# A change to a kernel

A Trainium2 kernel in Tile for eight cores. Each change is traced through the code before it is run; then its result is given, and at the end why.

## The inputs

From the reference program:

~~~python
D_MODEL = 1024
BATCH = 1
SEQ = 2048
DEPTH = 1
GRID_W = 64
CTX_LEN = 256
D_MIX = D_MODEL
D_CONF = D_MIX // 4
D_SC = D_MIX // 4
GLA_HEADS = 4
GLA_DK = D_MIX // 4 // GLA_HEADS
GLA_DV = D_MIX // 2 // GLA_HEADS
GLA_RANK = 16
GLA_TAU = 16.0
GLA_CHUNK = 32
CONF_K = 31
SC_K = 3
N_EXPERTS = 16
EC_FACTOR = 2
D_EXPERT = D_MODEL
EPS = 1e-6
CONF_IN = 2 * D_CONF
GLA_QK = GLA_HEADS * GLA_DK
GLA_V = GLA_HEADS * GLA_DV
SC_IN = 3 * D_SC
OFF_Q = CONF_IN
OFF_K = OFF_Q + GLA_QK
OFF_V = OFF_K + GLA_QK
OFF_AF = OFF_V + GLA_V
OFF_AB = OFF_AF + GLA_RANK
OFF_R = OFF_AB + GLA_RANK
OFF_SC = OFF_R + GLA_V
D_IN = OFF_SC + SC_IN
SPLITS = [OFF_Q, OFF_K, OFF_V, OFF_AF, OFF_AB, OFF_R, OFF_SC]
kernel_name = 'hybrid_conformer_gla_shortconv_ec_moe_dit'
~~~

The reference program's inputs, by name, type and shape, before any split over the cores:

~~~text
x: bfloat16 [1, 2048, 1024]
c: bfloat16 [1, 1024]
ctx: bfloat16 [1, 256, 1024]
c_ctx: bfloat16 [1024]
ada_w: bfloat16 [1, 1024, 6144]
ada_b: bfloat16 [1, 6144]
norm1_w: bfloat16 [1, 1024]
norm2_w: bfloat16 [1, 1024]
w_in: bfloat16 [1, 1024, 2848]
conf_dw_w: bfloat16 [1, 31, 256]
conf_dw_b: bfloat16 [1, 256]
conf_ln_w: bfloat16 [1, 256]
conf_ln_b: bfloat16 [1, 256]
gla_wa_f: bfloat16 [1, 16, 256]
gla_ba_f: bfloat16 [1, 256]
gla_wa_b: bfloat16 [1, 16, 256]
gla_ba_b: bfloat16 [1, 256]
gla_gn_w: bfloat16 [1, 512]
sc_w: bfloat16 [1, 3, 256]
sc_b: bfloat16 [1, 256]
w_out: bfloat16 [1, 1024, 1024]
router_w: bfloat16 [1, 1024, 16]
exp_w1: bfloat16 [1, 16, 1024, 1024]
exp_w3: bfloat16 [1, 16, 1024, 1024]
exp_w2: bfloat16 [1, 16, 1024, 1024]
final_norm_w: bfloat16 [1024]
~~~

## The kernel

This version passes the check below. Parts that the changes do not touch are left out, as marked.

~~~python
import numpy as np
import ml_dtypes
import concourse.bass as bass
from concourse import mybir
from concourse.libnrt import PhysicalAddress, get_dma_mask_from_physical, logical_to_physical_core_id
BF = mybir.dt.bfloat16
F16 = mybir.dt.float16
F32 = mybir.dt.float32
I32 = mybir.dt.int32
U32 = mybir.dt.uint32
A = mybir.AluOpType
AF = mybir.ActivationFunctionType
AX = mybir.AxisListType
P = 128
D = 1024
KT = 8
SEQ = 2048
TOK = 256
CAP = 256
WIN = 64
HW = WIN // 16
OVF = CAP - WIN
EPS = 1e-6
GROUPS = [list(range(8))]
O_Q, O_K, O_V, O_AF, O_R, O_SC, D_IN = 512, 768, 1024, 1536, 1568, 2080, 2848
def input_shard_spec():
    ax = ("core_a", "core_b", "hbm")
    return {
        "ada_w": (None, None, ax),
        "exp_w1": (None, ax, None, None),
        "exp_w3": (None, ax, None, None),
        "exp_w2": (None, ax, None, None),
    }
def _pid_table():
    rows = np.zeros((8, 170), np.float32)
    for r in range(8):
# ... lines 37 to 57 left out
    return rows
def _mask34():
    m = np.zeros((8, 96), np.float32)
    for r in range(8):
        f, b = float(r < 4), float(r >= 4)
        m[r, 0:16] = f
        m[r, 16:32] = b
        m[r, 32] = f
        m[r, 33] = b
        m[r, 64:96] = m[r, 0:32]
    return m
def kernel(tc, ins, outs):
    nc = tc.nc
    V, S, G, T, SY = nc.vector, nc.scalar, nc.gpsimd, nc.tensor, nc.sync
# ... lines 72 to 74 left out
    eye = np.eye(P, dtype=np.float32)
# ... lines 76 to 79 left out
    cb = np.concatenate([eye, wd, trl, blk, np.tile(np.arange(256)[None, :], (P, 1))], 1).astype(bf)
# ... lines 81 to 105 left out
    modr = nc.dram_tensor("modr", [24, P], F32)
    h2_all = nc.dram_tensor("h2_all", [SEQ, D], F16)
    ysend = [nc.dram_tensor("ysend%d" % e, [8 * WIN, D if e == 0 else D // 2], BF) for e in range(3)]
    ovf = [nc.dram_tensor("ovf%d" % e, [8 * OVF, D], BF) for e in range(2)]
    ovr = [nc.dram_tensor("ovr%d" % e, [8 * OVF, D], BF) for e in range(2)]
    def allgather(dst, src, pattern, local=False):
        with tc.collective(replica_groups=GROUPS, shared_outs=[dst], sems=1) as cc:
            (rv,) = cc.sems
            inc = cc.remote_dma_broadcast_einops(dst, src, remote_sem=rv, repeat=pattern)
            cc.wait_inc(rv, inc, acquire=[dst])
    def alltoall(dst, src, pattern):
        with tc.collective(replica_groups=GROUPS, shared_outs=[dst], sems=1) as cc:
            (rv,) = cc.sems
            inc = cc.remote_dma_broadcast_einops(dst, src, remote_sem=rv, rearrange=pattern)
            cc.wait_inc(rv, inc, acquire=[dst])
    with tc.sbuf_pool(name="const", bufs=1) as cp, tc.sbuf_pool(name="big", bufs=1) as wp, \
            tc.sbuf_pool(name="keep", bufs=1) as kp:
        cbt = cp.tile([P, 4 * P + 256], BF, name="cbt")
# ... lines 124 to 128 left out
        par = cp.tile([P, P], BF, name="par")
        par2 = cp.tile([P, P], BF, name="par2")
        pidt = cp.tile([P, 170], F32, name="pidt")
        ltm = cp.tile([P, 2 * P], I32, name="ltm")
        cft = cp.tile([P, 8], F32, name="cft")
        selt = cp.tile([6, P + 2], BF, name="selt")
        tvt = cp.tile([P, 16, 3], BF, name="tvt")
        d0t = cp.tile([P, 64], F32, name="d0t")
        ones2 = cp.tile([P, 256], BF, name="ones2")
        ones = ones2[:, 0:P]
        onef = cp.tile([P, P], F32, name="onef")
        eps = cp.tile([P, 1], F32, name="eps")
        one1 = cp.tile([P, 1], F32, name="one1")
        epso = cp.tile([P, 1], F32, name="epso")
        zrow = cp.tile([P, D], BF, name="zrow")
        dum = cp.tile([P, 1], F32, name="dum")
        M5b = kp.tile([P, D], F32, name="M5b")
        FNb = kp.tile([P, D], BF, name="FNb")
        rw = kp.tile([P, KT, 16], BF, name="rw")
        with tc.sbuf_pool(name="mix", bufs=1) as mp, tc.psum_pool(name="ps1", bufs=1) as pp:
            def ps():
                return pp.tile([P, 512], F32, name="mm", tag="mm", bufs=4)
            def pstr(dt=F16):
                return pp.tile([P, 1024], dt, name="tr", tag="tr", bufs=2)
            tc_ms = tc.manual_schedule(engines={mybir.EngineType.PE, mybir.EngineType.Activation, mybir.EngineType.DVE, mybir.EngineType.SP, mybir.EngineType.Pool})
            tc_ms.__enter__()
            adat = wp.tile([P, KT, 768], BF, name="adat", offset=49152)
            xt = mp.tile([P, 2, D], BF, name="xt", tag="t_sc")
            xh = mp.tile([2, D], BF, name="xh", tag="t_xh")
            cx = mp.tile([P, 2, D], BF, name="cx", tag="t_cx")
            xsrc = ins["x"][0]
            winA = wp.tile([P, KT, 1056], BF, name="winA", offset=0)
# ... lines 161 to 182 left out
            wap = mp.tile([96, 4, P], BF, name="wap")
            wac = mp.tile([96, 64], BF, name="wac")
            wac2 = mp.tile([96, 2, 64], BF, name="wac2")
            m34 = mp.tile([96, 1], F32, name="m34")
            aT = mp.tile([96, 512], F16, name="aT")
            Pp = mp.tile([P, 5, 257], F32, name="Pp")
# ... lines 189 to 203 left out
            parT = cp.tile([P, P], F32, name="parT")
            idf16 = cp.tile([P, P], F16, name="idf16")
            idf32 = cp.tile([P, P], F32, name="idf32")
            ss = mp.tile([P, 5], F32, name="ss")
# ... lines 208 to 211 left out
            sT = mp.tile([P, 16], F32, name="sT")
            S.activation(out=sT[:], in_=parT[:, 0:16], func=AF.Silu)
            S.preload_act_table_set("natural_log_exp_and_others")
            shl = mp.tile([P, 4, 8], BF, name="shl")
# ... lines 216 to 226 left out
            msb = mp.tile([P, 6, 2], F32, name="msb")
            mtmp = mp.tile([P, 6, 2], F32, name="mtmp")
# ... lines 229 to 231 left out
            mall = cp.tile([P, 8, 6, 2], F32, name="mall")
            allgather(mall[:], msb[:], "R p q c -> S p R q c")
            winC = wp.tile([P, KT, 512], BF, name="winC", offset=16896)
            winR = wp.tile([P, KT, 512], BF, name="winR", offset=25088)
            winS = wp.tile([P, KT, 768], BF, name="winS", offset=33280)
            wck = mp.tile([P, KT, 2, 64], BF, name="wck", tag="t_wck")
            wcv = mp.tile([P, KT, P], BF, name="wcv", tag="t_wcv")
# ... lines 239 to 262 left out
            xT = kp.tile([P, KT, 258], BF, name="xT", tag="xT")
            rs = mp.tile([P, 5], F32, name="rs")
            junk = wp.tile([P, D], BF, name="junk", offset=71680)
            junk2 = wp.tile([P, D], BF, name="junk2", offset=73728)
# ... lines 267 to 270 left out
            S.activation(out=rs[:, 0:3], in_=rs[:, 0:3], func=AF.Exp, scale=-0.5)
            def xtrans(k2):
                t = pstr(BF)
                for u in range(2):
                    k = 2 * k2 + u
                    for i in range(2):
                        T.transpose(t[:, u * 258 + i * P:u * 258 + (i + 1) * P], xt[:, i, k * P:(k + 1) * P], ident)
                    T.transpose(t[:, u * 258 + 256:u * 258 + 258], xh[0:2, k * P:(k + 1) * P], ident[0:2, 0:2])
                o_ = xT[:, 2 * k2:2 * k2 + 2, :].rearrange("p a n -> p (a n)")
                if k2 < 2:
                    S.activation(out=o_, in_=t[:, 0:516], func=AF.Copy)
                else:
                    V.tensor_copy(o_, t[:, 0:516])
# ... lines 284 to 291 left out
            dgr = wp.tile([P, 2, 3, P], BF, name="dgr", offset=65536 + 4096)
# ... lines 293 to 296 left out
            rsb = mp.tile([P, 1024], F32, name="rsb", tag="tB")
# ... lines 298 to 305 left out
            ssc = mp.tile([P, 2], F32, name="ssc")
            S.activation(out=junk[:], in_=cx[:, 0, :], func=AF.Square, accum_out=ssc[:, 0:1])
            xrt = mp.tile([P, KT * 258], F32, name="xr", tag="tX")
            xr = xrt[:].rearrange("p (k n) -> p k n", k=KT)
            def xrm(E, k2):
                E.tensor_tensor(out=xr[:, 2 * k2:2 * k2 + 2, :], in0=xT[:, 2 * k2:2 * k2 + 2, :], in1=rsb[:, 0:258].unsqueeze(1).to_broadcast([P, 2, 258]), op=A.mult)
            xrm(G, 1)
            xrm(V, 0)
            mod = cp.tile([P, 48, 2], F32, name="mod")
            V.tensor_tensor(out=mod[:], in0=mall[:].rearrange("p r q c -> p (r q) c"),
                            in1=parT[:, 32:80].unsqueeze(2).to_broadcast([P, 48, 2]), op=A.add)
            g1 = cp.tile([P, 8, 2], F32, name="g1")
            V.scalar_tensor_tensor(out=g1[:], in0=mod[:, 8:16, :], scalar=1.0,
                                   in1=parT[:, 16:24].unsqueeze(2).to_broadcast([P, 8, 2]), op0=A.add, op1=A.mult)
            xrm(G, 3)
            xrm(V, 2)
            cxn = wp.tile([P, 2, D], F16, name="cxn", offset=65536)
# ... lines 323 to 325 left out
            hT = mp.tile([P, 2, KT, 258], F16, name="hT")
            hcT = mp.tile([P, KT, 256], F16, name="hcT", tag="t_hc")
            hxt = mp.tile([P, 1024], F32, name="hxt", tag="tC")
            for k in range(KT):
                hx = hxt[:, (k % 3) * 260:(k % 3) * 260 + 258]
                S.activation(out=hx, in_=xr[:, k, :], func=AF.Identity, scale=g1[:, k, 0:1], bias=mod[:, k, 0:1])
                if k == 2:
# ... lines 333 to 335 left out
                V.tensor_copy(hT[:, 0, k, :], hx)
                V.tensor_tensor(out=hT[:, 1, k, :], in0=hx, in1=hT[:, 0, k, :], op=A.subtract)
            for i in range(2):
                G.tensor_scalar(out=cxn[:, i, :], in0=cx[:, i, :], scalar1=ssc[:, i:i + 1], scalar2=None, op0=A.mult)
            def proj(o_, w_, cols, n=256):
                for k in range(2 * KT):
                    T.matmul(o_, lhsT=w_[:, k // 2, cols], rhs=hT[:, k % 2, k // 2, 0:n], start=(k == 0), stop=(k == 2 * KT - 1))
            pa = ps()
            proj(pa[0:32, 0:256], winA, slice(O_AF - O_Q, O_AF - O_Q + 32))
            pq0 = ps()
            for i in range(2):
                proj(pq0[:, i * 256:(i + 1) * 256], winA, slice(256 * i, 256 * i + P))
            V.tensor_copy(aT[0:32, 0:256], pa[0:32, 0:256])
            V.tensor_tensor(out=aT[64:96, 0:256], in0=pa[0:32, 0:256], in1=aT[0:32, 0:256], op=A.subtract)
            lea = wp.tile([P, 5, 256], F32, name="lea", offset=57088)
            pz4 = pp.tile([P, 4, 256], F32, name="pz4", tag="oT", bufs=1)
            for dp in range(4):
                T.matmul(pz4[:, dp, :], lhsT=wap[:, dp, :], rhs=aT[:, 0:256], start=True, stop=True)
            qf = mp.tile([P, 2, 256], F32, name="qf")
            kf = mp.tile([P, 2, 256], F32, name="kf")
            qk16 = mp.tile([P, 2, 2, 256], F16, name="qk16")
            q16, k16 = qk16[:, 0, :, :], qk16[:, 1, :, :]
            def qkout(pr, pq_, pk_):
                S.activation(out=qf[:, pr, :], in_=pq_, func=AF.Copy, scale=0.125 / 64)
                S.activation(out=kf[:, pr, :], in_=pk_, func=AF.Copy)
                V.tensor_copy(qk16[:, 0, pr, :], qf[:, pr, :])
                V.tensor_copy(qk16[:, 1, pr, :], kf[:, pr, :])
# ... lines 363 to 367 left out
            for k4 in range(2):
# ... lines 369 to 372 left out
                ctt.append(t)
            def scan(dp, zsrc):
                V.scalar_tensor_tensor(out=lea[:, dp, :], in0=zsrc, scalar=0.0, in1=lea[:, dp, :], op0=A.min, op1=A.subtract)
                lr = lea[:, dp, ::-1] if dp in (2, 3) else lea[:, dp, :]
                V.tensor_tensor_scan(out=Pp[:, dp, 1:257], data0=ones2[:], data1=lr, initial=0.0, op0=A.mult, op1=A.add)
# ... lines 378 to 380 left out
            dT = mp.tile([P, 4, 256], F32, name="dT", tag="tA")
# ... lines 382 to 384 left out
            pq1 = ps()
            proj(pq1[:, 0:256], winA, slice(P, 2 * P))
            proj(pq1[:, 256:512], winA, slice(256 + P, 256 + 2 * P))
            vt = mp.tile([P, 2, 512], F16, name="vt")
            pvs = []
            def vproj(tt):
                pv = ps()
                for k in range(2 * KT):
                    T.matmul(pv[:], lhsT=hT[:, k % 2, k // 2, tt * P:(tt + 1) * P], rhs=winA[:, k // 2, O_V - O_Q:O_V - O_Q + 512], start=(k == 0), stop=(k == 2 * KT - 1))
                pvs.append(pv)
# ... lines 395 to 399 left out
            par2T = cp.tile([P, 80], F32, name="par2T")
# ... lines 401 to 403 left out
            cdg = [wp.tile([P, 31, P], BF, name="cdg%d" % ct, offset=(86016, 49152)[ct]) for ct in range(2)]
            cwt = mp.tile([P, 2, 31], F32, name="cwt")
            G.memset(zrow[:], 0.0)
            zp = mp.tile([P, 2, 4, 94], F16, name="zp")
# ... lines 408 to 412 left out
            gsb = mp.tile([P, 4], F32, name="gsb")
            V.tensor_copy(gsb[:], Pp[:, 0:4, 256])
            gall = mp.tile([P, 8, 4], F32, name="gall")
# ... lines 416 to 427 left out
            Pm = Pp[:, 0:4, 1:257]
            def dmul(out_f, k_f, e_f, out_b, k_b, e_b):
                V.tensor_tensor(out=out_f, in0=k_f, in1=e_f, op=A.mult)
                V.tensor_tensor(out=out_b, in0=k_b, in1=e_b, op=A.mult)
            kk = mp.tile([P, 4, 640], F16, name="kk")
            ek = wp.tile([P, 4, 640], F16, name="ek", offset=65536)
            eo = wp.tile([P, 4, 448], F16, name="eo", offset=65536 + 5120)
            S.activation(out=ek[:, :, 384:640], in_=dT[:], func=AF.Exp, scale=-1.0 / 16)
            ec1 = wp.tile([P, 256], F32, name="ec1", offset=62208)
# ... lines 437 to 439 left out
            ec2 = wp.tile([P, 256], F32, name="ec2", offset=63232)
# ... lines 441 to 450 left out
            dmul(kk[:, 0:2, 384:640], k16, ek[:, 0:2, 384:640], kk[:, 2:4, 384:640], k16, ek[:, 2:4, 384:640][:, :, ::-1])
            kcT = mp.tile([P, 256], F16, name="kcT")
            V.tensor_tensor(out=kcT[:], in0=pk[:, 0:256], in1=ec2[:], op=A.mult)
            vc = mp.tile([P, 2, P], F16, name="vc")
            V.tensor_copy(vc[:], pv[:, 0:256].rearrange("p (t v) -> p t v", t=2))
            kt_tok = wp.tile([P, 2, 5, P], F16, name="kt_tok", offset=45568)
# ... lines 457 to 462 left out
            usb = mp.tile([P, 5, P], F16, name="usb", tag="t_xh")
            uall = wp.tile([P, 8, 5, P], F16, name="uall", offset=75776)
# ... lines 465 to 478 left out
            def conf(ct):
                pc = ps()
                proj(pc[:, 256:512], winC, slice(256 + ct * P, 256 + (ct + 1) * P))
                proj(pc[:, 0:256], winC, slice(ct * P, (ct + 1) * P))
                return pc
            pcs = [conf(0), conf(1)]
            dkt = mp.tile([P, KT * 258], F32, name="dk", tag="tX")
# ... lines 486 to 491 left out
            dq = mp.tile([P, 4, 256], F32, name="dq", tag="tB")
            V.tensor_tensor(out=dq[:, :, 0:192].rearrange("p a (i n) -> p a i n", i=3), in0=Pm[:, :, 64:256].rearrange("p a (i n) -> p a i n", i=3),
                            in1=Pp[:, 0:4, 64:256:64].unsqueeze(3).to_broadcast([P, 4, 3, 64]), op=A.subtract)
            dd = mp.tile([P, 4, 256], F32, name="dd", tag="tC")
# ... lines 496 to 499 left out
            edq = wp.tile([P, 4, 256], F32, name="edq", offset=93952)
            edk = mp.tile([P, 4, 256], F32, name="edk", tag="tA")
# ... lines 502 to 504 left out
            cw = mp.tile([P, 4, 9, 8], F32, name="cw")
# ... lines 506 to 509 left out
            cl = mp.tile([P, 4, 9], F32, name="cl")
# ... lines 511 to 515 left out
            for ct in range(2):
                sg_ = wp.tile([P, 256], F32, name="sg_%d" % ct, offset=64256)
# ... lines 518 to 520 left out
            mixT = mp.tile([P, KT, 256], F16, name="mixT", tag="t_hc")
            def shortconv(ct):
                pg, px_, pb = ps(), ps(), ps()
                for (pt, base) in ((pg, 256), (px_, 512), (pb, 0)):
                    proj(pt[:, 0:258], winS, slice(base + ct * P, base + (ct + 1) * P), 258)
                cg = wp.tile([P, 258], F32, name="cg%d" % ct, offset=45568)
                S.activation(out=cg[:], in_=pg[:, 0:258], func=AF.Copy)
                zs = wp.tile([P, 258], F32, name="zs%d" % ct, offset=46656)
                V.tensor_tensor(out=zs[:, 1:258], in0=px_[:, 0:257], in1=cg[:, 0:257], op=A.mult)
                V.tensor_tensor(out=zs[:, 0:1], in0=px_[:, 257:258], in1=cg[:, 257:258], op=A.mult)
                V.tensor_scalar(out=zs[:, 0:1], in0=zs[:, 0:1], scalar1=pidt[:, 163:164], scalar2=None, op0=A.mult)
                V.tensor_scalar(out=zs[:, 257:258], in0=zs[:, 257:258], scalar1=pidt[:, 162:163], scalar2=None, op0=A.mult)
                acc = wp.tile([P, 256], F32, name="acc%d" % ct, offset=47744)
                V.tensor_scalar(out=acc[:], in0=zs[:, 0:256], scalar1=par2T[:, 68 + ct:69 + ct], scalar2=par2T[:, 74 + ct:75 + ct], op0=A.mult, op1=A.add)
                V.scalar_tensor_tensor(out=acc[:], in0=zs[:, 1:257], scalar=par2T[:, 70 + ct:71 + ct], in1=acc[:], op0=A.mult, op1=A.add)
                V.scalar_tensor_tensor(out=acc[:], in0=zs[:, 2:258], scalar=par2T[:, 72 + ct:73 + ct], in1=acc[:], op0=A.mult, op1=A.add)
                V.tensor_tensor(out=mixT[:, 6 + ct, :], in0=pb[:, 0:256], in1=acc[:], op=A.mult)
            shortconv(0)
            qo = wp.tile([P, 4, 2, 256], F16, name="qo", offset=8192)
            qd = wp.tile([P, 4, 2, 256], F32, name="qd", offset=0)
            kd = wp.tile([P, 4, 256], F32, name="kd", offset=12288)
            qst = mp.tile([P, 4, 256], F16, name="qst")
# ... lines 543 to 545 left out
            for I in range(1, 4):
                w_ = 64 * I
                dmul(kk[:, 0:2, o:o + w_], k16[:, :, 0:w_], ek[:, 0:2, o:o + w_],
                     kk[:, 2:4, o:o + w_], k16[:, :, 256 - w_:256], ek[:, 2:4, o:o + w_][:, :, ::-1])
                o += w_
            dmul(kd[:, 0:2, :], kf[:], edk[:, 0:2, :], kd[:, 2:4, :], kf[:], edk[:, 2:4, :][:, :, ::-1])
            for hb in range(2):
                hs = slice(hb * 64, hb * 64 + 64)
                dmul(qo[hs, 0:2, hb, 64:256], q16[hs, :, 64:256], eo[hs, 0:2, 0:192],
                     qo[hs, 2:4, hb, 0:192], q16[hs, :, 0:192], eo[hs, 2:4, 0:192][:, :, ::-1])
                dmul(qd[hs, 0:2, hb, :], qf[hs, :, :], edq[hs, 0:2, :], qd[hs, 2:4, hb, :], qf[hs, :, :], edq[hs, 2:4, :][:, :, ::-1])
            dmul(qst[:, 0:2, :], q16, eo[:, 0:2, 192:448], qst[:, 2:4, :], q16, eo[:, 2:4, 192:448][:, :, ::-1])
            dg = wp.tile([P, 36, P], F16, name="dg", offset=65536)
            G.tensor_tensor(out=dg[:], in0=ident.unsqueeze(1).to_broadcast([P, 36, P]),
                            in1=cl[:].rearrange("p a b -> p (a b)").unsqueeze(2).to_broadcast([P, 36, P]), op=A.mult)
            pcv = pp.tile([P, 512], F32, name="pcv", tag="tr", bufs=2)
# ... lines 562 to 565 left out
            zc = mp.tile([P, 2, 256], F32, name="zc", tag="t_wck")
            zcb = wp.tile([P, 2, 256], F16, name="zcb", offset=23872)
# ... lines 568 to 570 left out
            oT = pp.tile([P, 4, 256], F32, name="oT", tag="oT", bufs=1)
            sc = mp.tile([P, 2, 2, 2, 256], F16, name="sc", tag="t_sc")
            def scores(pr):
                so = [ps(), ps()]
                sd = pp.tile([P, 512], F32, name="sd", tag="tr", bufs=2)
# ... lines 576 to 613 left out
            wo = wp.tile([P, KT, D], BF, name="wo", offset=49152)
            SY.dma_start(out=wo[:], in_=ins["w_out"][0].rearrange("(k p) n -> p k n", p=P))
            ew = {}
            def expert_load(e, i, off, after=None):
                nm = ("exp_w1", "exp_w3", "exp_w2")[i]
                t = wp.tile([P, KT, D], BF, name="%s_%d" % (nm, e), offset=off)
                if after is not None:
                    G.tensor_copy(t[0:1, 0, 0:1], after)
                SY.dma_start(out=t[:], in_=ins[nm][0, e].rearrange("(k p) n -> p k n", p=P))
                ew[e, i] = t
# ... lines 624 to 633 left out
            g2 = cp.tile([P, 3, 8], F32, name="g2")
# ... lines 635 to 637 left out
            rwt = mp.tile([P, 1024], F32, name="rwt", tag="tA")
# ... lines 639 to 641 left out
            rwb = mp.tile([P, 2, 2, KT, 16], BF, name="rwb")
# ... lines 643 to 646 left out
            zsq = mp.tile([P, 2, 256], BF, name="zsq")
            S.activation(out=zsq[:], in_=zc[:], func=AF.Square)
            uctx = mp.tile([P, 4, P], F16, name="uctx", tag="t_uc")
# ... lines 650 to 658 left out
            sin = mp.tile([P, 2, 4, P], F16, name="sin")
# ... lines 660 to 663 left out
            rg = mp.tile([P, 4, 256], F16, name="rg", tag="t_wcv")
            def rproj(rr):
                pr_ = ps()
                for i in range(2):
                    proj(pr_[:, i * 256:(i + 1) * 256], winR, slice((2 * rr + i) * P, (2 * rr + i + 1) * P))
                return pr_
            prs = [rproj(0)]
            S.preload_act_table_set("natural_log_exp_and_others")
            osq = mp.tile([P, 4, 256], F16, name="osq", tag="t_xh")
# ... lines 673 to 682 left out
            rso5 = mp.tile([P, 5, 256], F32, name="rso5")
# ... lines 684 to 694 left out
            GB = wp.tile([P, 2, D], F32, name="GB", offset=86016)
            SY.dma_start(out=GB[:], in_=modr[0:16, :].rearrange("(a k) p -> a (k p)", a=2).unsqueeze(0).to_broadcast([P, 2, D]))
            SY.dma_start(out=M5b[:], in_=modr[16:24, :].rearrange("k p -> (k p)").unsqueeze(0).to_broadcast([P, D]))
            expert_load(0, 1, 16384)
# ... lines 699 to 718 left out
            S.preload_act_table_set("natural_log_exp_and_others")
            x1t = kp.tile([P, KT, 256], F32, name="x1T", tag="x1T")
            xsq = mp.tile([P, KT, 256], BF, name="xsq", tag="t_sc")
            xhl = mp.tile([P, KT * 258 * 2], BF, name="xhl", tag="tX")[:, 0:KT * 512].rearrange("p (a k n) -> p a k n", a=2, k=KT)
            plT = pp.tile([P, 512], F32, name="plT", tag="tr", bufs=2)
            pcr = pp.tile([P, 512], F32, name="pcr", tag="tr", bufs=2)
# ... lines 725 to 729 left out
            gb16 = wp.tile([P, 2, D], F16, name="gb16", offset=94208)
            V.tensor_copy(gb16[:], GB[:])
            def logits(dt2):
                for a, c in ((0, 0), (0, 1), (1, 0)):
                    for k in (2 * dt2, 2 * dt2 + 1):
                        for tt in range(2):
                            T.matmul(plT[:, tt * 16:(tt + 1) * 16], lhsT=xhl[:, a, k, tt * P:(tt + 1) * P], rhs=rwb[:, c, 0, k, :], start=(nmm[0] == 0), stop=True, skip_group_check=True)
                            nmm[0] += 1
                    if a == 0 and c == 1:
                        for k in (2 * dt2, 2 * dt2 + 1):
                            for tt in range(2):
                                T.matmul(plT[:, 64 + tt:65 + tt], lhsT=xsq[:, k, tt * P:(tt + 1) * P], rhs=ones[:, 0:1], start=False, stop=True, skip_group_check=True)
# ... lines 742 to 760 left out
            logits(2)
            logits(3)
            fes = mp.tile([P, 1024], F32, name="fes", tag="tB")
# ... lines 764 to 766 left out
            aff = kp.tile([P, 2, 16], F32, name="aff")
# ... lines 768 to 783 left out
            a3 = mp.tile([P, 2, 8, 3, 2], BF, name="a3", tag="t_xh")
# ... lines 785 to 790 left out
            a3T = mp.tile([48, 256], BF, name="a3T", tag="t_uc")
# ... lines 792 to 795 left out
            row6 = wp.tile([6, 8, 256], BF, name="row6", offset=49152)
            h2 = wp.tile([P, 2, D], F16, name="h2", offset=53248)
            alltoall(row6[:], a3T[:], "R (S c) t -> S c R t")
            hn = mp.tile([P, KT * 258 * 2], F16, name="hn", tag="tX")[:, 0:2 * D].rearrange("p (t d) -> p t d", t=2)
# ... lines 800 to 808 left out
        with tc.sbuf_pool(name="moe", bufs=1) as mp, tc.sbuf_pool(name="moew", bufs=2) as m2:
            slots = mp.tile([P, 4, 4], F32, name="slots")
            pT = mp.tile([P, 2, HW, 256], BF, name="pT")
            with tc.psum_pool(name="ps2", bufs=1) as pp:
                def ps():
                    return pp.tile([P, 512], F32, name="mm", tag="mm", bufs=2)
                def pstr(dt=F16):
                    return pp.tile([P, 1024], dt, name="tr", tag="tr", bufs=2)
                tc_m2 = tc.manual_schedule(engines={mybir.EngineType.PE, mybir.EngineType.Activation, mybir.EngineType.DVE})
                tc_m2.__enter__()
                big = [pp.tile([P, 1024], F32, name="big%d" % i, tag="big%d" % i, bufs=1) for i in range(2)]
                for q in range(4):
                    T.matmul(big[q // 2][:, (q % 2) * 512:(q % 2 + 1) * 512], lhsT=selt[:, 0:P], rhs=row6[:, 2 * q:2 * q + 2, :].rearrange("p r t -> p (r t)"), start=True, stop=True)
                x1 = mp.tile([P, 2, D], F32, name="x1")
                lo = mp.tile([P, 1], F32, name="lo")
                base = mp.tile([P, 1], F32, name="base")
                thr = mp.tile([P, 1], I32, name="thr")
                cnt = mp.tile([P, 1], F32, name="cnt")
                flg = mp.tile([P, 1], BF, name="flg")
                V.memset(lo[:], 0.0)
                cj = mp.tile([P, 1024], BF, name="cj", tag="t_ob")
                ca = mp.tile([P, 1024], BF, name="ca", tag="t_j2")
                sga = mp.tile([P, 1], F32, name="sga")
                V.tensor_scalar(out=thr[:], in0=cft[:, 1:2], scalar1=float(1 << 24), scalar2=None, op0=A.mult)
                for ps_i in range(4):
# ... lines 834 to 840 left out
                    if ps_i == 0:
                        pA = pp.tile([P, 512], F32, name="pA", tag="pA", bufs=1)
# ... lines 843 to 848 left out
                lo2 = mp.tile([P, 2], F32, name="lo2")
# ... lines 850 to 852 left out
                th = mp.tile([P, 2, 2], I32, name="th")
# ... lines 854 to 856 left out
                mk = mp.tile([P, 2, 2, 16], BF, name="mk")
                mge = mp.tile([P, 2, 16], BF, name="mge")
                Atj = mp.tile([P, 2, 16], F32, name="Atj")
# ... lines 860 to 867 left out
                inc = mp.tile([P, 4, 16], F32, name="inc")
                incf = inc[:].rearrange("p a j -> p (a j)")
                V.tensor_tensor_scan(out=incf, data0=d0t[:], data1=pc_[:, 64:128], initial=0.0, op0=A.mult, op1=A.add)
                for tt in range(2):
                    px = pp.tile([P, 1024], F32, name="px", tag="big%d" % tt, bufs=1)
# ... lines 873 to 875 left out
                need = mp.tile([P, 2], F32, name="need")
                V.tensor_scalar(out=need[:], in0=inc[:, 0:2, 15], scalar1=-1.0, scalar2=float(CAP), op0=A.mult, op1=A.add)
                V.tensor_scalar(out=need[:], in0=need[:], scalar1=0.0, scalar2=None, op0=A.max)
                off = mp.tile([P, 4, 16], F32, name="off")
                V.tensor_tensor(out=off[:].rearrange("p a j -> p (a j)"), in0=incf, in1=pc_[:, 64:128], op=A.subtract)
                pos = mp.tile([P, 4, 16], F32, name="pos")
                V.tensor_tensor(out=pos[:].rearrange("p a j -> p (a j)"), in0=off[:].rearrange("p a j -> p (a j)"), in1=pc_[:, 0:64], op=A.add)
                nb = need[:].unsqueeze(2).to_broadcast([P, 2, 16])
                sel_ = mp.tile([P, 2, 16], F32, name="sel_")
# ... lines 885 to 891 left out
                slm = mp.tile([P, 2, 16], F32, name="slm")
                V.scalar_tensor_tensor(out=slm[:], in0=pos[:, 0:2, :], scalar=1.0, in1=sel_[:], op0=A.add, op1=A.mult)
                V.tensor_scalar(out=slm[:], in0=slm[:], scalar1=-1.0, scalar2=None, op0=A.add)
                lp = mp.tile([P, 2, 16], F32, name="lp")
# ... lines 896 to 899 left out
                lps = mp.tile([P, 8, 2, 2], BF, name="lps")
                V.tensor_scalar(out=lps[:].rearrange("p s t e -> p e s t"), in0=lp[:].rearrange("p e (s t) -> p e s t", t=2), scalar1=-1.0, scalar2=None, op0=A.add)
                hi_ = mp.tile([P, 2, 16], F32, name="hi_")
                V.tensor_scalar(out=hi_[:], in0=slm[:], scalar1=float(P), scalar2=None, op0=A.is_ge)
                V.scalar_tensor_tensor(out=slm[:], in0=hi_[:], scalar=-float(P), in1=slm[:], op0=A.mult, op1=A.add)
                tv4 = mp.tile([P, 2, 16, 2, 4], BF, name="tv4")
                tvl = mp.tile([P, 2, 16, 4], BF, name="tvl")
# ... lines 907 to 912 left out
                idx = mp.tile([P, 4], U32, name="idx")
                dst = mp.tile([P, 4], U32, name="dst")
                dsf = mp.tile([P, 4, 2], F32, name="dsf")
                xss = []
                for e in range(2):
                    oh = mp.tile([P, 16, P], BF, name="oh%d" % e, tag="t_oh", bufs=2)
# ... lines 919 to 925 left out
                    for s_ in range(2 * e, 2 * e + 2):
                        xs = m2.tile([P, D], F16, name="xs", bufs=4)
# ... lines 928 to 930 left out
                V.tensor_scalar(out=dsf[:, :, 0], in0=slots[:, :, 2], scalar1=float(WIN), scalar2=-1.0, op0=A.mult, op1=A.add)
# ... lines 932 to 934 left out
                cn = mp.tile([1, 2, 8], F32, name="cn")
                cmx = mp.tile([1, 1], F32, name="cmx")
                call = mp.tile([1, 8], F32, name="call")
                cmi = mp.tile([1, 1], I32, name="cmi")
# ... lines 939 to 941 left out
                lpr = mp.tile([P, 8, 2, 2], BF, name="lpr")
# ... lines 943 to 947 left out
                xsT = mp.tile([P, KT, 512], F16, name="xsT")
            with tc.psum_pool(name="ps3", bufs=1) as pp:
# ... lines 950 to 952 left out
                def xst(e):
                    for u in range(2):
                        s_ = 2 * e + u
                        t = pp.tile([P, 1024], F16, name="tr", tag="tr", bufs=2)
                        for k in range(KT):
                            T.transpose(t[:, k * P:(k + 1) * P], xss[s_][:, k * P:(k + 1) * P], idf16[:])
                        tv_ = t[:].rearrange("p (k n) -> p k n", k=KT)
                        if u:
                            V.tensor_copy(xsT[:, :, s_ * P:(s_ + 1) * P], tv_)
                        else:
                            S.activation(out=xsT[:, :, s_ * P:(s_ + 1) * P], in_=tv_, func=AF.Copy)
                pqs, lfs = {}, {}
                def combine_pq(tt, e):
                    if e == 0:
                        pqs[tt] = m2.tile([P, 2, HW, 8, 16], BF, name="pq", bufs=1)
                        lfs[tt] = m2.tile([P, 8, 2], F32, name="lf")
                        V.tensor_copy(lfs[tt][:], lpr[:, :, tt, :])
                    pq, lf = pqs[tt], lfs[tt]
                    V.tensor_tensor(out=pq[:, e].rearrange("p h r l -> p r h l"), in0=iota[:, 0:WIN].rearrange("p (h l) -> p h l", h=HW).unsqueeze(1).to_broadcast([P, 8, HW, 16]),
                                    in1=lf[:, :, e].unsqueeze(2).unsqueeze(3).to_broadcast([P, 8, HW, 16]), op=A.is_equal)
                    V.tensor_tensor(out=pq[:, e], in0=pq[:, e], in1=aff[:, tt, e:16:2].unsqueeze(1).unsqueeze(3).to_broadcast([P, HW, 8, 16]), op=A.mult)
                def combine_pT(tt):
                    t = pp.tile([P, 1024], BF, name="tr", tag="tr", bufs=2)
                    for e in range(2):
                        for h in range(HW):
                            T.transpose(t[:, (HW * e + h) * P:(HW * e + h + 1) * P], pqs[tt][:, e, h, :, :].rearrange("p r l -> p (r l)"), ident)
                    V.tensor_copy(pT[:, :, :, tt * P:(tt + 1) * P], t[:, 0:2 * HW * P].rearrange("p (e h n) -> p e h n", e=2, h=HW))
                ew1, ew3, ew2 = [[ew.get((e, i)) for e in range(2)] for i in range(3)]
                yr = [mp.tile([P, HW, D], BF, name="yr0", tag="t_yr0")]
                yh = [mp.tile([P, HW, D // 2], BF, name="yh%d" % hf) for hf in range(2)]
                ysk = [[mp.tile([P, D], BF, name="ys0%d" % s_) for s_ in range(2)], [wp.tile([P, D], BF, name="ys1%d" % s_, offset=45056 + 2048 * s_) for s_ in range(2)]]
                sct = {}
                xst(0)
                for e in range(2):
                    hid = m2.tile([P, KT, 256], BF, name="hid")
                    for f in range(KT):
# ... lines 989 to 994 left out
                        ph = pp.tile([P, 512], F32, name="ph", tag="ph", bufs=3)
# ... lines 996 to 999 left out
                        sl = m2.tile([P, 256], BF, name="sl")
# ... lines 1001 to 1004 left out
                    def down(s_, hf, o_):
                        py = pp.tile([P, 512], F32, name="py", tag="py", bufs=2)
                        for f in range(KT):
                            T.matmul(py[:], lhsT=hid[:, f, s_ * P:(s_ + 1) * P], rhs=ew2[e][:, f, hf * 512:(hf + 1) * 512],
                                     start=(f == 0), stop=(f == KT - 1))
                        V.tensor_tensor(out=o_, in0=py[:], in1=M5b[:, hf * 512:(hf + 1) * 512], op=A.mult)
                    def scatter(q, s_, i_):
                        sct[q, s_] = G.indirect_dma_start(out=ysend[q][:, :], out_offset=bass.IndirectOffsetOnAxis(ap=dst[:, e * 2 + s_:e * 2 + s_ + 1], axis=0),
                                             in_=i_, in_offset=None, bounds_check=8 * WIN - 1, oob_is_err=False)
                        if s_:
                            tc.declare_no_dep(sct[q, 1].ins, sct[q, 0].ins, reason="the two scatters into a send buffer write different rows")
                    def send(q, o_):
                        alltoall(o_, ysend[q][:, :].rearrange("(s h l) d -> s h l d", s=8, h=HW), "R S h l d -> S (R l) h d")
                    if e == 0:
# ... lines 1019 to 1032 left out
                acc = [pp.tile([P, 512], F32, name="ph", tag="ph", bufs=3) for _ in range(3)] + [pp.tile([P, 512], F32, name="py", tag="py", bufs=2)]
                def combine(e, hf, tt):
                    for h in range(HW):
                        T.matmul(acc[2 * tt + hf][:], lhsT=pT[:, e, h, tt * P:(tt + 1) * P], rhs=yh[hf][:, h, :] if e else yr[0][:, h, hf * 512:(hf + 1) * 512],
                                 start=(e == 0 and h == 0), stop=(e == 1 and h == HW - 1), skip_group_check=True)
# ... lines 1038 to 1042 left out
                with tc.If(most > WIN):
                    of = mp.tile([P, 2, 32], F32, name="of")
                    od = mp.tile([P, 4], U32, name="od")
                    gi = mp.tile([P, 32], U32, name="gi")
# ... lines 1047 to 1060 left out
                    for e in range(2):
# ... lines 1062 to 1066 left out
                        for r in range(8):
                            for tt in range(2):
                                gr = wp.tile([P, D], BF, name="gr%d%d%d" % (e, r, tt), offset=40960 + 2048 * tt)
# ... lines 1070 to 1078 left out
                ob = mp.tile([P, 2, D], BF, name="ob", tag="t_ob")
                xf = wp.tile([P, 2, D], F32, name="xf", offset=32768)
                osb = [[wp.tile([P, 4, D], BF, name="osb%d%d" % (tt, g), offset=16384 * tt + 8192 * g) for g in range(2)] for tt in range(2)]
                ss = mp.tile([P, 2, 2], F32, name="ss3")
                rs = mp.tile([P, 2], F32, name="rs3")
                for tt in range(2):
                    junk = mp.tile([P, D], F32, name="junk2", tag="t_j2")
# ... lines 1086 to 1122 left out
~~~

## The check

Each version is built for the chip and then run in the instruction-level simulator with its race detector on. The run must end, and the outputs must be finite and agree with the reference within bounds. A version can fail by a data race, a semaphore race, a deadlock, NaN or inf, wrong values, a read of memory that it has not written, or a refusal by the build. The simulator fills memory that was never written with NaN and refuses most reads of bytes that still belong to an earlier tile. Tile gives a tile its slot at its first write; tiles of one tag take their slots in the order in which the code first writes them, while other ready work may be reordered; a deadlock over slots is found when the kernel is built. The race detector takes semaphore waits and drains, with what follows from them, as order. Queue order serves between TensorE's matmuls and transposes, except in the row-tile case below; on another engine it does not order a compute instruction's write after an earlier compute instruction's read, whatever the distance. It also counts as data races, when nothing orders them, two engines on one PSUM bank and 32-partition quadrant, reads included; two matmuls from different row tiles of one tiling mode into one bank and quadrant; and two Pool instructions in which different Q7 cores both read or both write the same 16 partitions, the cores being counted from each operand's start partition. A wait on an engine's compute instruction covers its earlier compute instructions. Most reads of SBUF or PSUM bytes last written under another tensor's name are refused, padding included.

## Change 1, to the kernel above

~~~diff
--- before.py
+++ after.py
@@ -23,6 +23,7 @@
 EPS = 1e-6
 GROUPS = [list(range(8))]
 O_Q, O_K, O_V, O_AF, O_R, O_SC, D_IN = 512, 768, 1024, 1536, 1568, 2080, 2848
+DBG = None
 def input_shard_spec():
     ax = ("core_a", "core_b", "hbm")
     return {
@@ -72,6 +73,12 @@
     out = outs[0]
     bf = ml_dtypes.bfloat16
     pid = nc.partition_id()
+    def dbg(name, ap):
+        if DBG is None:
+            return
+        d = nc.dram_tensor("dbg_" + name, list(ap.shape), ap.dtype)
+        SY.dma_start(out=d[tuple(slice(None) for _ in ap.shape)], in_=ap)
+        DBG[name] = "dbg_" + name
     eye = np.eye(P, dtype=np.float32)
     wd = np.ones((P, P), np.float32) + eye
     lt = (np.arange(P)[None, :] < np.arange(P)[:, None]).astype(np.int32)
@@ -314,6 +321,7 @@
             mod = cp.tile([P, 48, 2], F32, name="mod")
             V.tensor_tensor(out=mod[:], in0=mall[:].rearrange("p r q c -> p (r q) c"),
                             in1=parT[:, 32:80].unsqueeze(2).to_broadcast([P, 48, 2]), op=A.add)
+            dbg("mod", mod[:])
             g1 = cp.tile([P, 8, 2], F32, name="g1")
             V.scalar_tensor_tensor(out=g1[:], in0=mod[:, 8:16, :], scalar=1.0,
                                    in1=parT[:, 16:24].unsqueeze(2).to_broadcast([P, 8, 2]), op0=A.add, op1=A.mult)
@@ -328,23 +336,24 @@
             hxt = mp.tile([P, 1024], F32, name="hxt", tag="tC")
             for k in range(KT):
                 hx = hxt[:, (k % 3) * 260:(k % 3) * 260 + 258]
-                S.activation(out=hx, in_=xr[:, k, :], func=AF.Identity, scale=g1[:, k, 0:1], bias=mod[:, k, 0:1])
+                S.activation(out=hT[:, 0, k, :], in_=xr[:, k, :], func=AF.Identity, scale=g1[:, k, 0:1], bias=mod[:, k, 0:1])
                 if k == 2:
                     S.activation(out=junk[:], in_=cx[:, 1, :], func=AF.Square, accum_out=ssc[:, 1:2])
                     S.activation(out=ssc[:], in_=ssc[:], func=AF.Ln, scale=1.0 / D, bias=eps[:])
                     S.activation(out=ssc[:], in_=ssc[:], func=AF.Exp, scale=-0.5)
-                V.tensor_copy(hT[:, 0, k, :], hx)
-                V.tensor_tensor(out=hT[:, 1, k, :], in0=hx, in1=hT[:, 0, k, :], op=A.subtract)
+                V.scalar_tensor_tensor(out=hx, in0=xr[:, k, :], scalar=g1[:, k, 0:1], in1=hT[:, 0, k, :], op0=A.mult, op1=A.subtract)
+                V.tensor_scalar(out=hT[:, 1, k, :], in0=hx, scalar1=mod[:, k, 0:1], scalar2=None, op0=A.add)
             for i in range(2):
                 G.tensor_scalar(out=cxn[:, i, :], in0=cx[:, i, :], scalar1=ssc[:, i:i + 1], scalar2=None, op0=A.mult)
-            def proj(o_, w_, cols, n=256):
-                for k in range(2 * KT):
-                    T.matmul(o_, lhsT=w_[:, k // 2, cols], rhs=hT[:, k % 2, k // 2, 0:n], start=(k == 0), stop=(k == 2 * KT - 1))
+            def proj(o_, w_, cols, n=256, parts=1):
+                for k in range(KT):
+                    for c in range(parts):
+                        T.matmul(o_, lhsT=w_[:, k, cols], rhs=hT[:, c, k, 0:n], start=(k == 0 and c == 0), stop=(k == KT - 1 and c == parts - 1))
             pa = ps()
-            proj(pa[0:32, 0:256], winA, slice(O_AF - O_Q, O_AF - O_Q + 32))
+            proj(pa[0:32, 0:256], winA, slice(O_AF - O_Q, O_AF - O_Q + 32), parts=2)
             pq0 = ps()
             for i in range(2):
-                proj(pq0[:, i * 256:(i + 1) * 256], winA, slice(256 * i, 256 * i + P))
+                proj(pq0[:, i * 256:(i + 1) * 256], winA, slice(256 * i, 256 * i + P), parts=2)
             V.tensor_copy(aT[0:32, 0:256], pa[0:32, 0:256])
             V.tensor_tensor(out=aT[64:96, 0:256], in0=pa[0:32, 0:256], in1=aT[0:32, 0:256], op=A.subtract)
             lea = wp.tile([P, 5, 256], F32, name="lea", offset=57088)
@@ -353,13 +362,9 @@
                 T.matmul(pz4[:, dp, :], lhsT=wap[:, dp, :], rhs=aT[:, 0:256], start=True, stop=True)
             qf = mp.tile([P, 2, 256], F32, name="qf")
             kf = mp.tile([P, 2, 256], F32, name="kf")
-            qk16 = mp.tile([P, 2, 2, 256], F16, name="qk16")
-            q16, k16 = qk16[:, 0, :, :], qk16[:, 1, :, :]
             def qkout(pr, pq_, pk_):
                 S.activation(out=qf[:, pr, :], in_=pq_, func=AF.Copy, scale=0.125 / 64)
                 S.activation(out=kf[:, pr, :], in_=pk_, func=AF.Copy)
-                V.tensor_copy(qk16[:, 0, pr, :], qf[:, pr, :])
-                V.tensor_copy(qk16[:, 1, pr, :], kf[:, pr, :])
             qkout(0, pq0[:, 0:256], pq0[:, 256:512])
             S.activation(out=lea[:, 0:4, :], in_=pz4[:], func=AF.Abs)
             S.activation(out=lea[:, 0:4, :], in_=lea[:, 0:4, :], func=AF.Exp, scale=-1.0)
@@ -382,15 +387,16 @@
             V.tensor_tensor(out=dT[:], in0=Pm, in1=Pp[:, 0:4, 256:257].to_broadcast([P, 4, 256]), op=A.subtract)
             for k in range(KT):
                 S.activation(out=hcT[:, k, :], in_=ctt[k // 4][:, (k % 4) * 256:(k % 4 + 1) * 256], func=AF.Identity, scale=g1[:, k, 1:2], bias=mod[:, k, 1:2])
+            dbg("hcT", hcT[:])
             pq1 = ps()
-            proj(pq1[:, 0:256], winA, slice(P, 2 * P))
-            proj(pq1[:, 256:512], winA, slice(256 + P, 256 + 2 * P))
+            proj(pq1[:, 0:256], winA, slice(P, 2 * P), parts=2)
+            proj(pq1[:, 256:512], winA, slice(256 + P, 256 + 2 * P), parts=2)
             vt = mp.tile([P, 2, 512], F16, name="vt")
             pvs = []
             def vproj(tt):
                 pv = ps()
-                for k in range(2 * KT):
-                    T.matmul(pv[:], lhsT=hT[:, k % 2, k // 2, tt * P:(tt + 1) * P], rhs=winA[:, k // 2, O_V - O_Q:O_V - O_Q + 512], start=(k == 0), stop=(k == 2 * KT - 1))
+                for k in range(KT):
+                    T.matmul(pv[:], lhsT=hT[:, 0, k, tt * P:(tt + 1) * P], rhs=winA[:, k, O_V - O_Q:O_V - O_Q + 512], start=(k == 0), stop=(k == KT - 1))
                 pvs.append(pv)
             vproj(0)
             for k in range(KT):
@@ -448,7 +454,7 @@
             for tt in range(2):
                 for k in range(KT):
                     T.matmul(pv[:, tt * P:(tt + 1) * P], lhsT=hcT[:, k, tt * P:(tt + 1) * P], rhs=wcv[:, k, :], start=(k == 0), stop=(k == KT - 1))
-            dmul(kk[:, 0:2, 384:640], k16, ek[:, 0:2, 384:640], kk[:, 2:4, 384:640], k16, ek[:, 2:4, 384:640][:, :, ::-1])
+            dmul(kk[:, 0:2, 384:640], kf[:], ek[:, 0:2, 384:640], kk[:, 2:4, 384:640], kf[:], ek[:, 2:4, 384:640][:, :, ::-1])
             kcT = mp.tile([P, 256], F16, name="kcT")
             V.tensor_tensor(out=kcT[:], in0=pk[:, 0:256], in1=ec2[:], op=A.mult)
             vc = mp.tile([P, 2, P], F16, name="vc")
@@ -478,8 +484,8 @@
             allgather(uall[:], usb[:], "R p d v -> S p R d v")
             def conf(ct):
                 pc = ps()
-                proj(pc[:, 256:512], winC, slice(256 + ct * P, 256 + (ct + 1) * P))
-                proj(pc[:, 0:256], winC, slice(ct * P, (ct + 1) * P))
+                proj(pc[:, 256:512], winC, slice(256 + ct * P, 256 + (ct + 1) * P), parts=2)
+                proj(pc[:, 0:256], winC, slice(ct * P, (ct + 1) * P), parts=2)
                 return pc
             pcs = [conf(0), conf(1)]
             dkt = mp.tile([P, KT * 258], F32, name="dk", tag="tX")
@@ -545,16 +551,16 @@
             o = 0
             for I in range(1, 4):
                 w_ = 64 * I
-                dmul(kk[:, 0:2, o:o + w_], k16[:, :, 0:w_], ek[:, 0:2, o:o + w_],
-                     kk[:, 2:4, o:o + w_], k16[:, :, 256 - w_:256], ek[:, 2:4, o:o + w_][:, :, ::-1])
+                dmul(kk[:, 0:2, o:o + w_], kf[:, :, 0:w_], ek[:, 0:2, o:o + w_],
+                     kk[:, 2:4, o:o + w_], kf[:, :, 256 - w_:256], ek[:, 2:4, o:o + w_][:, :, ::-1])
                 o += w_
             dmul(kd[:, 0:2, :], kf[:], edk[:, 0:2, :], kd[:, 2:4, :], kf[:], edk[:, 2:4, :][:, :, ::-1])
             for hb in range(2):
                 hs = slice(hb * 64, hb * 64 + 64)
-                dmul(qo[hs, 0:2, hb, 64:256], q16[hs, :, 64:256], eo[hs, 0:2, 0:192],
-                     qo[hs, 2:4, hb, 0:192], q16[hs, :, 0:192], eo[hs, 2:4, 0:192][:, :, ::-1])
+                dmul(qo[hs, 0:2, hb, 64:256], qf[hs, :, 64:256], eo[hs, 0:2, 0:192],
+                     qo[hs, 2:4, hb, 0:192], qf[hs, :, 0:192], eo[hs, 2:4, 0:192][:, :, ::-1])
                 dmul(qd[hs, 0:2, hb, :], qf[hs, :, :], edq[hs, 0:2, :], qd[hs, 2:4, hb, :], qf[hs, :, :], edq[hs, 2:4, :][:, :, ::-1])
-            dmul(qst[:, 0:2, :], q16, eo[:, 0:2, 192:448], qst[:, 2:4, :], q16, eo[:, 2:4, 192:448][:, :, ::-1])
+            dmul(qst[:, 0:2, :], qf[:], eo[:, 0:2, 192:448], qst[:, 2:4, :], qf[:], eo[:, 2:4, 192:448][:, :, ::-1])
             dg = wp.tile([P, 36, P], F16, name="dg", offset=65536)
             G.tensor_tensor(out=dg[:], in0=ident.unsqueeze(1).to_broadcast([P, 36, P]),
                             in1=cl[:].rearrange("p a b -> p (a b)").unsqueeze(2).to_broadcast([P, 36, P]), op=A.mult)
@@ -661,7 +667,7 @@
             for hb in range(2):
                 hs = slice(hb * 64, hb * 64 + 64)
                 S.activation(out=sin[hs, hb, :, :].rearrange("p a n -> p (a n)"), in_=psi[hs, :], func=AF.Copy, scale=16.0)
-            rg = mp.tile([P, 4, 256], F16, name="rg", tag="t_wcv")
+            rg = wp.tile([P, 4, 256], F32, name="rg", offset=17408)
             def rproj(rr):
                 pr_ = ps()
                 for i in range(2):
@@ -716,6 +722,7 @@
                 hs2 = slice(2 * rr, 2 * rr + 2)
                 S.activation(out=rg[:, hs2, :].rearrange("p a n -> p (a n)"), in_=prs[rr][:], func=AF.Silu)
                 V.tensor_tensor(out=mixT[:, 2 + 2 * rr:4 + 2 * rr, :], in0=rg[:, hs2, :], in1=rso[:, hs2, :], op=A.mult)
+            dbg("mixT", mixT[:])
             S.preload_act_table_set("natural_log_exp_and_others")
             x1t = kp.tile([P, KT, 256], F32, name="x1T", tag="x1T")
             xsq = mp.tile([P, KT, 256], BF, name="xsq", tag="t_sc")
@@ -758,6 +765,7 @@
                         S.activation(out=xhl[:, 0, d2, :], in_=x1t[:, d2, :], func=AF.Copy)
                         (V if dt2 == 3 else G).tensor_tensor(out=xhl[:, 1, d2, :], in0=x1t[:, d2, :], in1=xhl[:, 0, d2, :], op=A.subtract)
                         S.activation(out=xsq[:, d2, :], in_=x1t[:, d2, :], func=AF.Square)
+            dbg("x1T", x1t[:])
             logits(2)
             logits(3)
             fes = mp.tile([P, 1024], F32, name="fes", tag="tB")
@@ -781,6 +789,7 @@
                     for k in range(4):
                         for a in range(2):
                             T.matmul(p_[:, k * P:(k + 1) * P], lhsT=xhl[:, a, hf * 4 + k, tt * P:(tt + 1) * P], rhs=ident, start=(a == 0), stop=(a == 1))
+            dbg("aff", aff[:])
             a3 = mp.tile([P, 2, 8, 3, 2], BF, name="a3", tag="t_xh")
             afv = aff[:].rearrange("p t (s e) -> p t s e", e=2)
             V.tensor_copy(a3[:, :, :, 0, :], afv)
@@ -846,6 +855,7 @@
                     V.scalar_tensor_tensor(out=lo[:], in0=pn[:, 0:1], scalar=st, in1=lo[:], op0=A.mult, op1=A.add)
                     if ps_i < 3:
                         V.scalar_tensor_tensor(out=thr[:], in0=cft[:, 1:2], scalar=st / 64, in1=lo[:], op0=A.mult, op1=A.add)
+                dbg("lo", lo[:])
                 lo2 = mp.tile([P, 2], F32, name="lo2")
                 V.tensor_scalar(out=lo2[:], in0=cft[:, 2:4], scalar1=lo[:], scalar2=None, op0=A.mult)
                 pt_ = ps()
@@ -928,6 +938,7 @@
                         G.indirect_dma_start(out=xs[:], out_offset=None, in_=h2_all[:, :],
                                              in_offset=bass.IndirectOffsetOnAxis(ap=idx[:, s_:s_ + 1], axis=0))
                         xss.append(xs)
+                dbg("slots", slots[:])
                 V.tensor_scalar(out=dsf[:, :, 0], in0=slots[:, :, 2], scalar1=float(WIN), scalar2=-1.0, op0=A.mult, op1=A.add)
                 V.tensor_tensor(out=dsf[:, :, 0], in0=dsf[:, :, 0], in1=slots[:, :, 3], op=A.add)
                 V.tensor_scalar(out=dsf[:, :, 1], in0=slots[:, :, 3], scalar1=float(WIN), scalar2=65536.0, op0=A.is_gt, op1=A.mult)
~~~

### Trace

1. The diff, hunk by hunk.
- `DBG = None`, `dbg(...)` and eight calls: the function returns at once while DBG is None.
- hT loop: ACT writes `hT[:, 0, k, :]` directly. V forms `hx = xr*g1 - hT0`, then `hT[:, 1] = hx + mod`.
- `proj` gains `parts=1` and its loops become k, then c. pa, pq0, pq1 and conf pass parts=2. rproj and shortconv take 1, and vproj uses part 0 only.
- `qk16`, `q16`, `k16` and their two copies are removed.
- Each `dmul` that read k16 or q16 now reads kf or qf.
- `rg` moves from mp tag "t_wcv", F16, to `wp.tile([P, 4, 256], F32, offset=17408)`.

2. The dbg calls. `if DBG is None: return` precedes any DRAM tensor or DMA. No instruction is added, and `mod[:]`, `hcT[:]` and the rest only build access patterns. This closes.

3. The hT loop. At k=0 ACT reads xr[:,0], g1 and mod and writes hT[:,0,0]. V then reads that F16 part, with scalar g1[:,0,0:1], into hxt columns 0:258, and adds mod[:,0,0:1]. At k=2 the columns are 520:778; at k=3 they are 0:258 again; at k=7 they are 260:518. Columns end at 778 of 1024. Is hx written before it is read? Yes: V's scalar_tensor_tensor writes it whole, and V's tensor_scalar reads it next. The Trainium skill's page on VectorE says program order does not make such a read safe, but Tile sees both accesses of `hx` and places the wait. The sum is (x·g − h0) + m, the remainder of the same affine. All operands are in SBUF at partition 0. hT[:,1] is written for every k, and proj reads it with c=1. The values are right.

4. xr and its successor. `dkt` has tag tX and follows xrt. V now also reads xr, through k=7. dkt's first write comes after conf, later in the code, so the extra readers end before that slot passes on. No cycle arises here.

5. `proj` flags. With parts=2: k=0,c=0 has start true; k=0,c=1 false; k=7,c=1 has stop true. With parts=1: k=0 starts and k=7 stops, 8 matmuls. Does a second group in a bank clear the first's bits harmfully? pq0's i=0 group finishes before i=1 starts, so nothing accumulates afterwards into its columns. The Trainium skill's PSUM page says that `first_mm` clears bits and not data, so the finished half stays. Closed.

6. Precision. r, the short convolution and v now use F16 h only. That is a relative rounding of about 2^-11 before contractions over 1024 terms. It can shift router affinities, and a changed top-256 choice would be visible. The printed lines do not bound this; it remains a possibility for wrong values.

7. The dmul operands. kf is [P,2,256] F32, and `kf[:, :, 0:w_]` for w_=64, 128, 192 matches ek[:, 0:2, o:o+w_]. The reversed side reads kf[:, :, 256-w_:256] against reversed ek. `qf[hs, :, 64:256]` is 192 wide, against eo 0:192. hs is 0:64 or 64:128 for both inputs, so the start quadrants agree. Who writes qf and kf? `qkout`, on ACT, for pr 0 and, as before, pr 1 in left-out lines; the passing `dmul(kd...)` and `dmul(qd...)` already need both whole. The scale 0.125/64 was in q16 as well, since it was copied from qf. Closed.

8. `rg`: size and neighbours. 4·256·4 = 4096 B, so the bytes are 17408 to 21504. Which tiles of wp cover them? winC: 16896 + 8·512·2 = 25088, so it covers them. winA ends at 16896; zcb starts at 23872; winR starts at 25088. winC is last read by `conf(1)`, far above. So far the bytes look free.

9. Does anything else claim them? `expert_load(0, 1, 16384)` makes `exp_w3_0`, KT·D·2 = 8·1024·2 = 16384 B, from 16384 to 32768. It contains the whole of rg. Its first write is the SY.dma_start inside expert_load; no `after` is passed.

10. Which is written first? `rg = wp.tile(...)` stands before the load, but the tile() call gives no slot. Old numbering: the load is at line 698, and the hunk at 716 shows rg's write `S.activation(out=rg[:, hs2, :]..., func=AF.Silu)`. That is after the load. Could an earlier write of rg be hidden in 673 to 694? Those lines are left out. The printed writer takes `prs[rr]` per rr into `rg[:, hs2, :]`, which covers rg in two halves; no other writer is seen. In code order exp_w3_0 therefore takes 16384 to 32768 first.

11. When is exp_w3_0 released? After its last reader. `ew1, ew3, ew2 = ...` is taken up in the moe section, and the expert matmuls into `ph` read it there. Those need xsT, which needs xss gathered from h2_all, which needs the slots, which need aff and the logits, which need x1t, which needs mixT through w_out.

12. The circle. `V.tensor_tensor(out=mixT[:, 2 + 2 * rr:4 + 2 * rr, :], in0=rg[...])` needs rg. rg's write on ACT needs bytes that exp_w3_0 holds. exp_w3_0's release needs the expert matmuls, and these need mixT. ACT, PE and DVE are under manual_schedule, so their later instructions cannot pass the blocked one. Nothing can free the bytes.

13. Could rg be given the bytes first, so that the load simply waits? That would be clean: rg is read last by the mixT product, and then the DMA goes. It needs the load to be held back on SP past rg's Silu. The printed load names no operand that depends on rg. Its own bytes come free when winA, winC, winR and zcb are done. winR's last reader is rproj(1), in left-out lines, and rg needs prs[1] from it for rr=1. zcb's last reader is also left out. So code order favours the load, and the way out is not shown by any printed line.

14. Before the change, rg sat in tag t_wcv of mp, 2048 B after wcv, and did not meet exp_w3_0. The deadlock is therefore new. Space: mp loses qk16's 2048 B and t_wcv stays 2048 B for wcv; wp gains no extent. No overflow.

15. Weighing. The arithmetic, flags and shapes of the other hunks hold, and reduced precision is only a possible shift. The overlap of rg (17408 to 21504) with the live exp_w3_0 (16384 to 32768) comes first, because slots are settled at the build. The forecast is a slot deadlock: rg waits for exp_w3_0, whose readers wait for rg's product. What remains for a pass is an order in which rg is placed before the load.

Verdict before the run: it deadlocks (chance of passing: 23 in 100).

### Result

The version deadlocked.

~~~text
concourse.bass_interp.DeadlockException: Deadlock detected!
Tile mm_1212 (needed by I-1230, InstMatmult from kernel.py::756) is waiting for a slot of tag 'mm' (without tag= or offset=, a tile's tag is its name) of pool 'ps1' (bufs=4); all of that tag's slots are held by mm_1095, mm_1154, mm_1210, mm_1211.
Tile rg_1094 (needed by I-1181, InstActivation from kernel.py::723) is waiting for a slot of tag 'offset=17408 bytes=4096 bufs=1 align_bytes=32' of pool 'big' (bufs=1); live tiles on the bytes of that tag's free slots: exp_w3_0_1146.
If the tiles on a line above must be live at the same time, raise bufs= for their tag or give some of them another tag.
If tiles on the same bytes must be live at the same time, give one of them other bytes, for example with offset= or a larger ring window.
Core 0, ins I-1182, InstTensorTensor from kernel.py::724 deadlocked waiting for instruction I-1181, InstActivation from kernel.py::723 to complete in instruction I-1182
Core 0, ins I-1183, InstActivation from kernel.py::723 deadlocked waiting for instruction I-1181, InstActivation from kernel.py::723 to start in instruction I-1183
Core 0, ins I-1184, InstTensorTensor from kernel.py::724 deadlocked waiting for instruction I-1183, InstActivation from kernel.py::723 to complete in instruction I-1184
Core 0, ins I-1184, InstTensorTensor from kernel.py::724 deadlocked waiting for instruction I-1182, InstTensorTensor from kernel.py::724 to start in instruction I-1184
Core 0, ins I-1185, InstLoadActFuncSet from kernel.py::726 deadlocked waiting for instruction I-1183, InstActivation from kernel.py::723 to start in instruction I-1185
Core 0, ins I-1207, InstTensorCopy from kernel.py::736 deadlocked waiting for instruction I-1184, InstTensorTensor from kernel.py::724 to start in instruction I-1207
Core 0, ins I-1209, InstTensorCopy from kernel.py::738 deadlocked waiting for instruction I-1207, InstTensorCopy from kernel.py::736 to start in instruction I-1209
[cut]
~~~

## Trying a fix

Steps 9 to 12 found this: rg_1094, needed by I-1181 at line 723, waits for offset 17408 while exp_w3_0_1146 holds it; the mm_1212 wait follows. rg can take 4096 bytes outside every expert tile. Tag t_wcv supplies them, and its growth equals the 2048 bytes of the removed qk16.

~~~diff
--- before.py
+++ after.py
@@ -668,5 +668,5 @@
                 hs = slice(hb * 64, hb * 64 + 64)
                 S.activation(out=sin[hs, hb, :, :].rearrange("p a n -> p (a n)"), in_=psi[hs, :], func=AF.Copy, scale=16.0)
-            rg = wp.tile([P, 4, 256], F32, name="rg", offset=17408)
+            rg = mp.tile([P, 4, 256], F32, name="rg", tag="t_wcv")
             def rproj(rr):
                 pr_ = ps()
~~~

In t_wcv the earlier printed holder is wcv, read last by the context value matmuls, so the Silu gets its slot without waiting for an expert. Pool mix gains 2048 bytes for the wider slot and has lost 2048 with qk16, so its total stays level. rg stays F32. The risk left is values: v, r and the short convolution use only the F16 part of h, and a changed router choice could show. Chance of passing: 71 in 100.

The patched version gave wrong values.

~~~text
AssertionError: relative error 2.725782e-02 > 2e-2
assert 0.027257819083536302 < 0.02
~~~

### A second try, on top of the first

The first fault is gone: the version runs to its end, and the error it hid now shows, relative error 0.02726 against 0.02. Step 6 named the likely source. With `parts=1`, `rproj` and `shortconv` read only `hT[:, 0]`, and `vproj` names that part alone, so each drops the remainder in `hT[:, 1]`; before the change all three summed 16 products, now 8. F16 rounding of h, up to 2^-11 relative, enters v, the gate and mixT, then x1T and the router logits. A changed expert choice is likely, though the message names no tensor. The other hunks only widen operands (kf, qf, rg) or form the same remainder. A repair must return the remainder to all three, since no printed line shows which one tolerates the loss; the default of `proj` covers two, `vproj` needs its own.

~~~diff
--- before.py
+++ after.py
@@ -346,5 +346,5 @@
             for i in range(2):
                 G.tensor_scalar(out=cxn[:, i, :], in0=cx[:, i, :], scalar1=ssc[:, i:i + 1], scalar2=None, op0=A.mult)
-            def proj(o_, w_, cols, n=256, parts=1):
+            def proj(o_, w_, cols, n=256, parts=2):
                 for k in range(KT):
                     for c in range(parts):
@@ -396,6 +396,6 @@
             def vproj(tt):
                 pv = ps()
-                for k in range(KT):
-                    T.matmul(pv[:], lhsT=hT[:, 0, k, tt * P:(tt + 1) * P], rhs=winA[:, k, O_V - O_Q:O_V - O_Q + 512], start=(k == 0), stop=(k == KT - 1))
+                for k in range(2 * KT):
+                    T.matmul(pv[:], lhsT=hT[:, k % 2, k // 2, tt * P:(tt + 1) * P], rhs=winA[:, k // 2, O_V - O_Q:O_V - O_Q + 512], start=(k == 0), stop=(k == 2 * KT - 1))
                 pvs.append(pv)
             vproj(0)
~~~

Every projection of h again sums 16 products in the order of the passing kernel, with one start and one stop per group, so the rounding of h leaves v, gate and short convolution. Both parts of hT are written before any reader; no tile, slot or byte changes. The direct hT write, F32 rg and the removed F16 copies stay. The risk is that those small differences alone still change a close router choice; it seems the lesser chance. Chance of passing: 88 in 100.

The patched version passed the check.

The run confirms that restoring `hT[:, 1]` to v, `rproj` and `shortconv` ends the value error; the patched version was not run on a chip. It cures the fault, but gives up the shorter sums in all three, and no run tested them apart or showed an expert choice change. The try's sentence that the other hunks "only widen operands (kf, qf, rg) or form the same remainder" overlooks the `dbg` hunks, which add no instruction.

## Why change 1 failed

A tile takes its bytes at its first write, not at its `tile()` call; the check's rules say so. Before the change `rg` was protected by `tag="t_wcv"` in pool `mix`, away from the expert weights in pool `big`.

The runs showed a second fault, and its rule is numerical. `hT[:, 0]` is h rounded to F16 and `hT[:, 1]` is the remainder. A product that reads both keeps nearly the whole of h; one that reads part 0 alone carries the rounding into its sum. `parts=1` and the shortened `vproj` left that remainder out of the gate, the short convolution and v. With these sums alone restored, the version passed, so together they carried the result over the bound. How the rounding grew into that error, through the router or directly, is not shown.

On a chip. The build stops while the instructions are being ordered, so no program exists and nothing reaches a chip.

The trace in hindsight. The forecast was right. Steps 9 to 12 decided it: the overlap, the order of first writes, and the dependence of the weights' release on `mixT`. One count is false: step 1 has "eight calls", but the diff adds seven (mod, hcT, mixT, x1T, aff, lo, slots); nothing hangs on it. Step 13 left open that `rg` might be placed first, since the readers of `winR` and `zcb` are partly left out; the message settles this. Step 10 rested on no earlier write of `rg` lying in left-out lines, and the message agrees. The precision doubt of step 6 proved real: the first try ran to wrong values, and the patched version, with the remainder back in the three sums, passed. Step 15 had weighed it as only a possible shift; the deadlock hid it.

To carry over. When a tile moves to a fixed offset, compare its byte range with every other fixed-offset tile of that pool, and order the two by first write, not by `tile()` call. If the tile written first is released only by work that needs the second, the build deadlocks. A deadlock also hides the values: a precision doubt left open in the trace still has to be settled after it.
